# A change to a kernel

A Trainium2 kernel in raw Bass. Each change is traced through the code before it is run; then its result is given, and at the end why.

## The inputs

From the reference program:

~~~python
D_MODEL = 2048
BATCH = 1
SEQ = 512
DEPTH = 1
DEC_BATCH = 8
DEC_SEQ = 1
PAST_LEN = 2048
PAGE_SIZE = 128
D_ATT = D_MODEL // 2
D_LRU = D_MODEL - D_ATT
HEAD_DIM = 128
N_ATT_HEADS = D_ATT // HEAD_DIM
N_LRU_BLOCKS = 8
LRU_BLOCK = D_LRU // N_LRU_BLOCKS
CONV_W = 4
LRU_C = 8.0
D_FF = 4 * D_MODEL
Q_BLOCK = 128
D_IN_COLS = 3 * D_ATT + N_ATT_HEADS + 2 * D_LRU
EPS = 1e-6
NEG_INF = -1e30
kernel_name = 'hymba_rglru_fox_decode_step'
~~~

The reference program's inputs, by name, type and shape:

~~~text
x_prompt: float32 [1, 512, 2048]
x_sample: float32 [8, 1, 2048]
cache_k: float32 [1, 160, 128, 8, 128]
cache_v: float32 [1, 160, 128, 8, 128]
cache_logf: float32 [1, 160, 128, 8]
state_conv: float32 [1, 8, 3, 1024]
state_h: float32 [1, 8, 1024]
page_table: int32 [8, 16]
g_mix: float32 [1, 2048]
w_in: float32 [1, 2048, 5128]
b_f: float32 [1, 8]
w_conv: float32 [1, 4, 1024]
b_conv: float32 [1, 1024]
w_gate_a: float32 [1, 8, 128, 128]
b_gate_a: float32 [1, 1024]
w_gate_x: float32 [1, 8, 128, 128]
b_gate_x: float32 [1, 1024]
lru_lambda: float32 [1, 1024]
g_att_out: float32 [1, 1024]
g_lru_out: float32 [1, 1024]
w_out: float32 [1, 2048, 2048]
g_ffn: float32 [1, 2048]
w_up: float32 [1, 2048, 8192]
w_down: float32 [1, 8192, 2048]
g_final: float32 [2048]
~~~

## The kernel

This version passes the check below. Parts that the changes do not touch are left out, as marked.

~~~python
from contextlib import ExitStack
import concourse.bass as bass
from concourse import mybir
F32 = mybir.dt.float32
F32R = mybir.dt.float32r
I32 = mybir.dt.int32
U32 = mybir.dt.uint32
ALU = mybir.AluOpType
ACT = mybir.ActivationFunctionType
AX = mybir.AxisListType
RED = bass.bass_isa.ReduceOp
P = 128
# ... lines 13 to 15 left out
def hymba_step(nc, x_prompt, x_sample, cache_k, cache_v, cache_logf, state_conv, state_h, page_table,
# ... lines 17 to 20 left out
    SEQ, D = x_prompt.shape[1], x_prompt.shape[2]
    NB = x_sample.shape[0]
    T = SEQ + NB
    HT = T // 2
    HB = SEQ - HT
    KD = D // P
    NH, HD = cache_k.shape[3], cache_k.shape[4]
    DA = NH * HD
    NL = (D - DA) // P
    NPG = page_table.shape[1]
    FF = w_up.shape[2]
    CW = w_conv.shape[1]
    TT = SEQ // P
# ... lines 34 to 38 left out
    NHH = NH // 2
    VQ = P // NHH
# ... lines 41 to 48 left out
    U_Q, U_L = 1, 1 + NH
# ... lines 50 to 56 left out
    OPS = UPS + DOWNS
    SLOT = tuple(i % 3 for i in range(UPS)) + (2, 0, 1, 2, 1, 0, 1, 2)
# ... lines 59 to 69 left out
    xT_spill = nc.dram_tensor("xT_spill", [P, KD, T], F32, kind="Internal").ap()
    with ExitStack() as ctx:
        def sb(name, shape, dt=F32, scope=ctx):
            return scope.enter_context(nc.sbuf_tensor(name, shape, dt))
# ... lines 74 to 79 stand in the diff
        sb("WH0_ring", [P, 1024], scope=tmp_scope)
        TMP0 = sb("TMP0", [P, 1024], scope=tmp_scope)
        sb("W_ring", [P, 3 * 1024], scope=tmp_scope)
        TMP1 = sb("TMP1", [P, 1024], scope=tmp_scope)
        TMP = [TMP0, TMP1]
# ... lines 85 to 91 stand in the diff
        XH = sb("XH", [P, KD, T], F32R, x_scope)
        XLF = sb("XLF", [P, KD, T], scope=tmp_scope)
        tmp_scope.close()
        XL = sb("XL", [P, KD, T], F32R, x_scope)
# ... lines 96 to 102 stand in the diff
        CNEG = sb("CNEG", [P, NL], scope=loop_scope)
        H0 = sb("H0", [P, NL, NB], scope=loop_scope)
        CST = sb("CST", [P, NL, NB * (CW - 1)], scope=loop_scope)
        XT = sb("XT", [P, TT, D], scope=first_scope)
# ... lines 107 to 129 left out
        first_scope.close()
        KR = sb("KR", [P, NKS, NH * HD], scope=mix_scope)
        VR = sb("VR", [P, NVS, NH * HD], scope=mix_scope)
        PP = sb("PP", [P, NH, NPG], scope=mix_scope)
        VOS = sb("VOS", [P, 2, HD], scope=mix_scope)
# ... lines 135 to 141 stand in the diff
        ktok = qcur[:, :].rearrange("p (j d) -> p j d", j=TT)
# ... lines 143 to 148 stand in the diff
        SC = sb("SC", [P, NH, NPG], scope=mix_scope)
        SHF = sb("SHF", [P, NH, NPG], scope=mix_scope)
        KS = sb("KS", [P, NH, NB], scope=mix_scope)
        VS = sb("VS", [P, NH, NB], scope=mix_scope)
        MX = sb("MX", [P, NH, NB], scope=mix_scope)
        M8 = sb("M8", [P, NH], scope=mix_scope)
        MALL = sb("MALL", [P, NH], scope=mix_scope)
        MR = sb("MR", [NH, 1], scope=mix_scope)
        MD = sb("MD", [NH, NH], scope=mix_scope)
# ... lines 158 to 166 left out
        SSL, SSA, RSL, RSA, NMEAN, TA, TB = (kr[:, n * T:(n + 1) * T] for n in range(7))
# ... lines 168 to 199 left out
        tile_out = [sem(f"tile_out{s}") for s in range(2)]
        consts_ready, table_in, xs_in = sem("consts_ready"), sem("table_in"), sem("xs_in")
# ... lines 202 to 207 left out
        spilled = sem("spilled")
# ... lines 209 to 218 left out
        cum_ps, suf_ps, cum_ready = sem("cum_ps"), sem("suf_ps"), sem("cum_ready")
        logf_out, pgt_in = sem("logf_out"), sem("pgt_in")
        qcol_ready, qb_ps, qb_ready = sem("qcol_ready"), sem("qb_ps"), sem("qb_ready")
        k_full = [sem(f"k_full{s}") for s in range(NKS)]
        v_full = [sem(f"v_full{s}") for s in range(NVS)]
        vo_clear, vo_saved, vo_cols = sem("vo_clear"), sem("vo_saved"), sem("vo_cols")
        k_scored, v_used = sem("k_scored"), sem("v_used")
        dve_prod = sem("dve_prod")
        qdf_ready, s_done, nm_ready, exp_done = sem("qdf_ready"), sem("s_done"), sem("nm_ready"), sem("exp_done")
# ... lines 228 to 253 left out
        def at(n, half):
            return n % 2, n // 2 + half
        def out_of_banks(t):
            return [(tile_out[0], (t + 1) // 2), (tile_out[1], t // 2)]
# ... lines 258 to 260 left out
        def one(i):
            return bass.ds(i, 1)
# ... lines 263 to 285 left out
        def slot_free(c, i):
            if isinstance(c, int) and c == 0 and i < UPS + 3:
                return tile_done, T_F + (3, 3, 4)[i - UPS]
            prev = max(n for n in range(i - OPS, i) if SLOT[n % OPS] == SLOT[i])
# ... lines 290 to 317 left out
        def _(sp):
# ... lines 319 to 347 left out
            sp.dma_start(xT_spill, A[:, :, :]).then_inc(spilled, 16)
# ... lines 349 to 361 left out
            sp.wait_ge(cum_ready, 3)
# ... lines 363 to 368 left out
            def step(i, head, prev, nxt, older=True):
# ... lines 370 to 372 left out
                for q in range(4):
# ... lines 374 to 380 left out
                    if head and q == 1:
                        if prev:
                            sp.wait_ge(gates_ps, i)
                        sp.dma_start(GW[:, 0, :], w_gate_a[0, one(i), :, :].rearrange("a p c -> p (a c)")).then_inc(gw_full, 16)
                        sp.dma_start(GW[:, 1, :], w_gate_x[0, one(i), :, :].rearrange("a p c -> p (a c)")).then_inc(gw_full, 16)
# ... lines 386 to 475 left out
            sp.wait_ge(k_out, NH * 16)
            sp.wait_ge(v_out, NH * 16)
        @block.gpsimd
# ... lines 479 to 487 stand in the diff
            pool.wait_ge(x_t, KD)
            pool.wait_ge(xs_t, 1)
            pool.wait_ge(ss0_ready, 1)
            pool.affine_select(out=low[:, :], in_=ones[:, :], compare_op=ALU.is_gt, fill=0.0, base=0,
                               pattern=[[-1, P]], channel_multiplier=1).then_inc(masks_ready, 1)
            pool.affine_select(out=tri[:, :], in_=ones[:, :], compare_op=ALU.is_ge, fill=0.0, base=0,
# ... lines 494 to 496 left out
            pool.affine_select(out=later_v, in_=low[:, :].rearrange("p (b n) -> p b n", b=NB), compare_op=ALU.is_gt,
                               fill=0.0, base=NPG, pattern=[[NPG, NB], [0, NPG]], channel_multiplier=-1)\
# ... lines 499 to 504 left out
            def load_keys(i, b):
                g = pool.value_load(PGT[0:1, one(i * NPG + b)], min_val=0, max_val=cache_k.shape[1] - 1)
                pool.dma_start(KR[:, b % NKS, :], k_pages[one(g), :, :].rearrange("a p f -> p (a f)")).then_inc(k_full[b % NKS], 16)
            def square_sum(n):
# ... lines 509 to 511 left out
                dst, w = (SSL, T) if n < NH else (SSA, SEQ)
                pool.tensor_tensor(dst[:, 0:w], dst[:, 0:w], NSQ[n % 2][:, 0:w], ALU.add).then_inc(nsq_used, 1)
# ... lines 514 to 532 left out
            pool.wait_ge(cum_ready, 3)
# ... lines 534 to 543 left out
            def accumulate(n, j0=0):
                with pool.Fori(j0, KD // 2 if n or j0 else KD // 2 - 2) as j:
                    for s in range(2):
# ... lines 547 to 549 left out
                        pool.tensor_tensor(ACC[:, :], ACC[:, :], SQ[:, s, :], ALU.add).then_inc(acc_used, 1)
# ... lines 551 to 565 left out
        def _(act):
            def split_hi(n, half, tiles=None, peeled=False):
# ... lines 568 to 571 left out
                nc.scalar.activation(WH[slot][:, :], RAW[:, slot, :], ACT.Copy).then_inc(hi_done, 1)
# ... lines 573 to 583 left out
            def head_square(n):
# ... lines 585 to 588 left out
                nc.scalar.activation(NSQ[n % 2][:, 0:w], A[:, k, 0:w], ACT.Square).then_inc(nsq_ready, 1)
            def lru_out(u):
                for m in range(2):
# ... lines 592 to 597 left out
                    nc.scalar.activation(A[:, k, :].rearrange("p (c t) -> p c t", c=2), pair_view(slot), ACT.Copy)\
                        .then_inc(tile_out[slot], 1)
# ... lines 600 to 616 left out
            nc.scalar.activation(PRM[:, :], PS[:, 7, 0:P], ACT.Copy).then_inc(table_ready, 1)
# ... lines 618 to 626 left out
            nc.scalar.activation(RS0[:, SEQ:T], PS[:, 6, KD * NB:(KD + 1) * NB], ACT.Copy).then_inc(rs0_ready, 1)
            split_hi(1, 0, peeled=True)
            for k in range(KD):
                act.wait_ge(xn_ready, k + 1)
                nc.scalar.activation(XH[:, k, :], XN0[:, k % 2, :], ACT.Copy).then_inc(xh_ready, 1)
            def query_out(n, half, k):
                slot = tile_wait(n, half)
                nc.scalar.activation(A[:, one(k), :].rearrange("p a (c t) -> p (a c) t", c=2),
                                     pair_view(slot), ACT.Copy).then_inc(tile_out[slot], 1)
            split_hi(U_Q + 1, 0)
            act.wait_ge(spilled, 16)
# ... lines 638 to 646 left out
            for g in range(2):
                act.wait_ge(past_t, g + 1)
                nc.scalar.activation(LT[:, 4 * g:4 * g + 4, :], PS[:, 4 + g, :], ACT.Copy).then_inc(past_ready, 1)
            split_hi(U_L - 1, 0)
            query_out(U_L - 2, 0, NH - 2)
            for g in range(2):
                act.wait_ge(suf_ps, g + 1)
                nc.scalar.activation(SUF[:, 4 * g:4 * g + 4, :, :], PS[:, 4 + g, :].rearrange("p (h b n) -> p h b n", h=4, b=NB),
                                     ACT.Copy).then_inc(cum_ready, 1)
            act.wait_ge(cum_ps, 1)
            nc.scalar.activation(FT[:, :, :], PS[:, 6, 0:TT * NH].rearrange("p (j h) -> p j h", j=TT), ACT.Copy,
# ... lines 658 to 663 stand in the diff
                ba, bx = PRM[:, one(R_BA + h)], PRM[:, one(R_BX + h)]
                nc.scalar.activation(PR[:, 0:SEQ], PS[:, 4, :], ACT.Sigmoid, bias=ba)
                nc.scalar.activation(PR[:, SEQ:T], PS[:, 6, 0:NB], ACT.Sigmoid, bias=ba)
                nc.scalar.activation(PR[:, T:T + SEQ], PS[:, 5, :], ACT.Sigmoid, bias=bx)
# ... lines 668 to 670 left out
                nc.scalar.activation(PT[:, 0:T], PR[:, 0:T], ACT.Tanh, scale=CPOS[:, one(h)])
                nc.scalar.activation(PR[:, 0:T], PR[:, 0:T], ACT.Exp, scale=CNEG[:, one(h)]).then_inc(decay_done, 1)
                between()
                act.wait_ge(ratio_ready, h + 1)
                nc.scalar.activation(PT[:, 0:T], PT[:, 0:T], ACT.Sqrt).then_inc(root_done, 1)
# ... lines 676 to 686 left out
            def transposed(h):
                for n, (c0, c1, bank) in enumerate(((0, 512, 4), (512, 896, 5), (896, 1280, 6))):
                    act.wait_ge(pt_ps, 3 * h + n + 1)
                    nc.scalar.activation(PT[:, c0:c1], PS[:, bank, 0:c1 - c0], ACT.Copy).then_inc(pt_ready, 1)
# ... lines 691 to 694 left out
            def values_out(h):
                act.wait_ge(v_used, NPG * (h + 1))
                nc.scalar.activation(VOS[:, :, :], VO.rearrange("p (a d) -> p a d", a=2), ACT.Copy).then_inc(vo_saved, 1)
            def values_in_place(h):
                act.wait_ge(vo_cols, h + 1)
                nc.scalar.activation(PVS[:, :, h] if isinstance(h, int) else PVS[:, :, one(h)].rearrange("p h a -> p (h a)"),
                                     VO_COLS, ACT.Copy).then_inc(pvs_ready, 1)
            def rows_out(full, dst, samples, i):
                nc.scalar.activation(dst[:, 0:HT], PS[:, 2 * full, 0:HT], ACT.Copy)
                nc.scalar.activation(dst[:, HT:SEQ], PS[:, 2 * full + 1, 0:HB], ACT.Copy)
                nc.scalar.activation(samples[:, one(i), :].rearrange("p a b -> p (a b)"), PS[:, 2 * full + 1, HB:HT], ACT.Copy)\
                    .then_inc(tile_out[full], 1)
            def step(i, head, prev, older=True, final=False):
                def broadcast_query():
                    if head:
                        act.wait_ge(qb_ps, i + 1)
# ... lines 711 to 722 left out
                if head:
                    slot = tile_wait(U_L, 2 * i)
# ... lines 725 to 729 left out
                if head:
                    if prev:
                        act.wait_ge(s_done, i)
# ... lines 733 to 739 left out
                if head:
                    rows_out(tile_wait(U_L + 1, 2 * i), vT, VS, i)
# ... lines 742 to 744 left out
                if head:
                    slot = tile_wait(U_L + 2, 2 * i)
# ... lines 747 to 751 left out
                    nc.scalar.activation(XW[:, W3 + SEQ:].rearrange("p (b j) -> p b j", j=CW)[:, :, W3],
                                         PS[:, 2 * slot + 1, HB:HT], ACT.Copy).then_inc(tile_out[slot], 1)
# ... lines 754 to 769 left out
                    slot = tile_wait(U_L + 3, 2 * i)
                    nc.scalar.activation(PT[:, T:2 * T].rearrange("p (a t) -> p a t", a=2), pair_view(slot),
                                         ACT.Gelu_apprx_tanh).then_inc(tile_out[slot], 1)
# ... lines 773 to 821 left out
            nc.scalar.activation(XH[:, 0:NH, SEQ:T], MG, ACT.Copy).then_inc(sample_hi, 1)
# ... lines 823 to 827 left out
            nc.scalar.activation(VROW.rearrange("p (a n) -> p a n", a=2), PS[0:NB, 6:8, :], ACT.Copy).then_inc(tail_ready, 1)
            lru_out(7)
            out_hi(9)
            def square_out(k):
                act.wait_ge(a_final, k + 1)
                act.wait_ge(acc_used, KD + k + 1)
                nc.scalar.activation(SQ[:, k % 2, :], A[:, k, :], ACT.Square).then_inc(acc_sq, 1)
# ... lines 835 to 837 left out
            for u in range(CH):
                if u < CH - 1:
                    out_hi(CH + u + 2)
                for a in (2 * u, 2 * u + 1):
                    act.wait_ge(x_final, a + 1)
                    act.wait_ge(acc_used, a + 1)
                    nc.scalar.activation(SQ[:, a % 2, :], A[:, OUT_ORDER[a], :], ACT.Square).then_inc(acc_sq, 1)
# ... lines 845 to 849 left out
            def ring_hi(c, i):
# ... lines 851 to 856 left out
                nc.scalar.activation(RING_H[SLOT[i]], RB[b], ACT.Copy).then_inc(f_hi, 1)
            def squares(n, sl):
# ... lines 859 to 861 left out
                nc.scalar.activation(HH[:, n, sl], hf[:, n, sl], ACT.Copy).then_inc(h_ready, 1)
# ... lines 863 to 879 left out
            def up_pair(c, j):
# ... lines 881 to 886 left out
                nc.scalar.activation(hf[:, 2 * j + 1, half[0]], PS[:, 0, 0:HT], ACT.Copy).then_inc(c_first, 1)
# ... lines 888 to 896 left out
            def down(c, first=False):
                if not first:
                    hidden_21(c, 1)
                for d in range(DOWNS - 1):
# ... lines 901 to 903 left out
                    if first and d == 4:
                        act.wait_ge(t_raw, 3)
                        nc.scalar.activation(XH[:, 0:KB, HT:T], XLF[:, 0:KB, HT:T], ACT.Copy).then_inc(t_hi, 1)
                ring_hi(c + 1, 1)
            def combined_hi(g):
                act.wait_ge(t_raw, g + 1)
                ks = slice(4 * g, 4 * g + 4)
                for n, s in enumerate((1.0, -1.0, -1.0)):
                    nc.scalar.activation(TH[n][:, ks, :], TF[n][:, ks, :], ACT.Copy, scale=s).then_inc(t_hi, 1)
            for n in range(CF):
# ... lines 914 to 918 left out
                nc.scalar.activation(hf[:, n, :].rearrange("p (a t) -> p a t", a=2), pair_view(slot), ACT.Relu).then_inc(tile_out[slot], 1)
# ... lines 920 to 934 left out
            def ys_rows(k):
                bank = 6 + k % 4 // 2
                act.wait_ge(y_t, k + 4)
                nc.scalar.activation(YS[:, k * P:(k + 2) * P], PS[0:NB, bank, 0:2 * P], ACT.Copy).then_inc(ys_ready[bank - 6], 1)
# ... lines 939 to 959 left out
            for j in range(2):
                nc.scalar.activation(YT[:, j, :], YT[:, j, :], ACT.Copy, scale=RK[:, j:j + 1]).then_inc(y_scaled[0], 1)
            nc.scalar.activation(YS[:, :], YS[:, :], ACT.Copy, scale=RK[0:NB, TT:TT + 1]).then_inc(y_scaled[0], 1)
        @block.vector
        def _(dve):
# ... lines 965 to 982 left out
            def inverse_root(g, y, m, banks, tiles):
                dve.wait_ge(root_ready, g)
                V.tensor_scalar(m.rearrange("p (a t) -> p a t", a=2), PS[:, banks:banks + 2, 0:HT], 1.0 / (P * tiles), EPS,
                                ALU.mult, ALU.add).then_inc(ms_read, 1)
                return inverse(y, m)
            def head_lo(k):
                dve.wait_ge(xh_ready, KD + (k + NH) % KD + 1)
                w = T if k >= NH else SEQ
                V.scalar_tensor_tensor(XL[:, k, 0:w], A[:, k, 0:w], PRM[:, R_GATT + k:R_GATT + k + 1],
                                       XH[:, k, 0:w].bitcast(F32), ALU.mult, ALU.subtract).then_inc(xl_ready, 1)
# ... lines 993 to 1002 left out
            V.tensor_scalar(MS0[:, :], MS0[:, :], 1.0 / D, EPS, ALU.mult, ALU.add).then_inc(ms0_ready, 1)
# ... lines 1004 to 1008 left out
            V.tensor_scalar(DGS[:, :], ident[0:NB, 0:NB], RK0[0:NB, TT:TT + 1], None, ALU.mult).then_inc(dg_ready, 1)
# ... lines 1010 to 1014 left out
            for k in range(0, KD, 2):
# ... lines 1016 to 1022 left out
                for n in (k, k + 1):
                    dve.wait_ge(xh_ready, n + 1)
                    V.tensor_tensor(XL[:, n, :], XN0[:, n % 2, :], XH[:, n, :].bitcast(F32), ALU.subtract).then_inc(xl_ready, 1)
# ... lines 1026 to 1029 left out
            V.tensor_scalar(YH[:, :].rearrange("p (a t) -> p a t", a=2), pair_view(slot)[0:NH], BF[:, 0:1], None, ALU.add)\
                .then_inc(tile_out[slot], 1)
# ... lines 1032 to 1055 left out
            V.scalar_tensor_tensor(LS[:, :, :], YF[:, :, :], 0.0, Z2[:, :, :], ALU.min, ALU.subtract).then_inc(logf_ready, 1)
# ... lines 1057 to 1062 left out
                .then_inc(state_ready, 1)
            dve.wait_ge(gather_in, 32)
            V.tensor_reduce(TOT[:, :], LG[:, :, :].rearrange("p k h -> p h k"), AX.X, ALU.add)
            dve.drain()
# ... lines 1067 to 1072 stand in the diff
                    split_lo(U_Q + 3 + s, j)
            dve.wait_ge(cum_ready, 3)
            V.memset(XW[:, 0:CW - 1], 0.0)
            def score(i, pages):
                for b in pages:
                    dve.wait_ge(k_full[b % NKS], 16 * (NPG // NKS * i + b // NKS + 1))
                    V.tensor_tensor(KR[:, b % NKS, :], KR[:, b % NKS, :], QB[:, :], ALU.mult).then_inc(dve_prod, 1)
                    dve.wait_ge(dve_prod, NPG * i + b + 1)
                    V.tensor_reduce(SC[:, :, b], KR[:, b % NKS, :].rearrange("p (h d) -> p h d", h=NH), AX.X, ALU.add)\
                        .then_inc(k_scored, 1)
            def denominators(h):
# ... lines 1084 to 1090 stand in the diff
                dve.wait_ge(decay_done, h + 1)
                V.tensor_tensor(U, R, R, ALU.mult)
                dve.drain()
                V.scalar_tensor_tensor(TH, U, 1.0, TH, ALU.add, ALU.mult).then_inc(ratio_ready, 1)
                meanwhile()
# ... lines 1096 to 1107 stand in the diff
            def conv(i):
                V.tensor_copy(XW[:, CW - 1 + SEQ:].rearrange("p (b j) -> p b j", j=CW)[:, :, 0:CW - 1],
                              CST[:, one(i), :].rearrange("p a (b j) -> p (a b) j", b=NB))
                dve.drain()
                dve.wait_ge(tile_out[1], at(U_L + 2, 2 * i)[1] + 1)
                tails = XW[:, CW - 1 + SEQ:].rearrange("p (b j) -> p b j", j=CW)
                for j in range(CW):
                    w = PRM[:, one(R_CONV + j * NL + i)]
                    for dst, src in ((XC[:, 0:SEQ], XW[:, j:j + SEQ]), (XC[:, SEQ:T], tails[:, :, j])):
# ... lines 1117 to 1124 left out
            def maximum(h):
# ... lines 1126 to 1128 left out
                V.tensor_scalar(MD[:, :], ident[0:NH, 0:NH], MR[:, 0:1], None, ALU.mult).then_inc(md_ready, 1)
            def shift(h, top, first=False):
                if not first:
                    dve.wait_ge(pp_ready, h)
                V.tensor_copy(MX[:, :, h] if isinstance(h, int) else MX[:, :, one(h)].rearrange("p h a -> p (h a)"), top)
                V.tensor_tensor(SHF[:, :, :], SC[:, :, :], top.unsqueeze(2).to_broadcast([P, NH, NPG]), ALU.subtract)\
                    .then_inc(shifted, 1)
            def step(i, head, prev, first=False, final=False):
# ... lines 1137 to 1155 stand in the diff
                if head:
                    score(i, range(2, 4))
                    split_lo(U_L + 2, 2 * i)
                if prev:
# ... lines 1160 to 1162 left out
                if prev:
# ... lines 1164 to 1176 left out
                if head:
# ... lines 1178 to 1183 left out
                    split_lo(U_L + 4, 2 * i)
                    if not prev:
                        score(i, range(12, 14))
                if head and not final:
                    last_scores(i)
            def last_scores(i):
                score(i, range(14, NPG))
                dve.drain()
# ... lines 1192 to 1200 stand in the diff
                dve.wait_ge(s_done, h + 1)
                for t in range(TT):
                    bank, c = S_AT[t]
                    V.tensor_reduce(NM[:, t:t + 1], PS[:, bank, c:c + (t + 1) * P], AX.X, ALU.max, negate=True)
# ... lines 1205 to 1218 left out
            step(NH - 1, True, True, final=True)
            prod, lfd, SN, DR, MM = mrg[0:5]
            E1, E2 = mrg[5:7]
            tmp = mrg[7]
            def heads_between():
                for k in range(NH + 4, KD - 1):
                    head_lo(k)
# ... lines 1226 to 1234 stand in the diff
            dve.wait_ge(mall_ready, 1)
            shift(NB - 1, MALL[:, :])
            denominators(NB - 1)
            normalized(NH - 1)
            split_lo(U_O + 3, 0)
            V.tensor_copy(QS, A[:, 0:NH, SEQ:T]).then_inc(queries_saved, 1)
# ... lines 1241 to 1264 left out
            V.tensor_tensor(E2, SN, MM, ALU.subtract).then_inc(merge_sub, 1)
# ... lines 1266 to 1279 left out
            V.tensor_tensor(MG, prod, PRM[:, R_GATT:R_GATT + NH].unsqueeze(2).to_broadcast([P, NH, NB]), ALU.mult).then_inc(merged, 1)
            V.tensor_tensor(MQ, prod, prod, ALU.mult)
            dve.drain()
            V.tensor_reduce(SSA[:, SEQ:T], MQ.rearrange("p h b -> p b h"), AX.X, ALU.add).then_inc(sample_ss, 1)
# ... lines 1284 to 1286 left out
            V.tensor_tensor(XL[:, 0:NH, SEQ:T], MG, XH[:, 0:NH, SEQ:T].bitcast(F32), ALU.subtract).then_inc(sample_lo, 1)
            def scaled(*tiles):
                for a in tiles:
                    k = OUT_ORDER[a]
                    slot, w = at(U_O + a, 0)
                    dve.wait_ge(tile_out[slot], w + 1)
                    V.tensor_tensor(A[:, k, :], A[:, k, :], RSL, ALU.mult)
                dve.drain()
                for a in tiles:
                    k = OUT_ORDER[a]
                    dve.wait_ge(xr_full[a % NXR], 16 * (a // NXR + 1))
                    V.tensor_tensor(A[:, k, :], A[:, k, :], XR[a % NXR], ALU.add).then_inc(xr_used, 1)
            def add_heads(u):
                for m, tmp_t in enumerate((TA, TB)):
                    slot = tile_wait(U_O + KD + 2 * u + m, 0)
                    V.tensor_tensor(tmp_t.rearrange("p (c t) -> p c t", c=2), pair_view(slot), RSA.rearrange("p (c t) -> p c t", c=2),
                                    ALU.mult).then_inc(tile_out[slot], 1)
                    dve.drain()
                    k = out_tile(u, m)
                    V.tensor_tensor(A[:, k, :], A[:, k, :], tmp_t, ALU.add).then_inc(x_final, 1)
            def ffn_lo(a):
                k = OUT_ORDER[a]
                dve.wait_ge(xh_ready, 2 * KD + a + 1)
                V.scalar_tensor_tensor(XL[:, k, :], A[:, k, :], PRM[:, R_GFFN + k:R_GFFN + k + 1], XH[:, k, :].bitcast(F32),
                                       ALU.mult, ALU.subtract).then_inc(xl_ready, 1)
# ... lines 1312 to 1325 left out
            def ring_lo(c, i):
                dve.wait_ge(f_hi, op_count(c, i) + 1)
                V.tensor_tensor(RING_L[SLOT[i]], RB[op_block(i)], RING_H[SLOT[i]].bitcast(F32), ALU.subtract).then_inc(f_lo, 1)
            def hidden_lo(c, n, sl, count):
                dve.wait_ge(h_ready, count)
                V.tensor_tensor(HL[:, n, sl], hf[:, n, sl], HH[:, n, sl].bitcast(F32), ALU.subtract).then_inc(hl_ready, 1)
# ... lines 1332 to 1336 left out
            def sum_1(c, j):
# ... lines 1338 to 1340 left out
                V.tensor_tensor(RB[b[1]], RB[b[1]], RB[b[2]], ALU.add).then_inc(f_sum, 1)
            def sum_2(c, j):
# ... lines 1343 to 1345 left out
                V.tensor_tensor(RB[b[1]], RB[b[1]], RB[b[0]], ALU.add).then_inc(f_sum, 1)
            def sum_3(c, j):
                b = BLOCKS[j]
                V.tensor_tensor(RB[b[2]], RB[b[2]], RB[b[0]], ALU.add).then_inc(f_sum, 1)
            def sum_4(c, j):
                b = BLOCKS[j]
                dve.wait_ge(f_lo, op_count(c, PROD * j + 3) + 1)
                V.tensor_tensor(RB[b[3]], RB[b[3]], RB[b[1]], ALU.add).then_inc(f_sum, 1)
            def combine(c, j, dst, src, bank, products_done):
                dve.wait_ge(up_done, up_count(c, PROD * j + products_done))
                V.tensor_tensor(dst, src, PS[:, bank, 0:HT], ALU.add).then_inc(combined_done, 1)
# ... lines 1357 to 1404 left out
            def down(c, first=False):
# ... lines 1406 to 1409 left out
                for d in range(DOWNS):
# ... lines 1411 to 1420 left out
                    if first and d == 5:
                        dve.wait_ge(t_hi, 7)
                        V.tensor_tensor(XL[:, 0:KB, HT:T], XLF[:, 0:KB, HT:T], XH[:, 0:KB, HT:T].bitcast(F32),
                                        ALU.subtract).then_inc(t_lo, 1)
# ... lines 1425 to 1452 left out
            def combined_lo(g):
                ks = slice(4 * g, 4 * g + 4)
                for n, s in enumerate((1.0, -1.0, -1.0)):
                    dve.wait_ge(t_hi, 3 * g + n + 1)
                    V.scalar_tensor_tensor(TL[n][:, ks, :], TF[n][:, ks, :], s, TH[n][:, ks, :].bitcast(F32),
                                           ALU.mult, ALU.subtract).then_inc(t_lo, 1)
# ... lines 1459 to 1469 left out
            for n in range(CF):
# ... lines 1471 to 1474 left out
                if n == 0:
                    dve.wait_ge(ss_done, 3)
                    V.tensor_scalar(RS[:, :].rearrange("p (a t) -> p a t", a=2), PS[:, 4:6, 0:HT], 1.0 / D, EPS,
                                    ALU.mult, ALU.add).then_inc(ms_read, 1)
# ... lines 1479 to 1522 left out
        def _(pe):
            mm = nc.tensor.matmul
# ... lines 1525 to 1539 left out
            def unit(n, half, tile, tile_half, insert={}, kts=range(KD), first=True, last=True, ready=None):
                slot, w = at(n, half)
                pair, tw = at(tile, tile_half)
                if first:
                    pe.wait_ge(lo_done, 2 * w + slot + 1)
                    if not (isinstance(tw, int) and tw == 0):
                        pe.wait_ge(tile_out[pair], tw)
# ... lines 1547 to 1553 left out
            def out_products(u, m, kts, insert={}, ready=None):
# ... lines 1555 to 1557 left out
                if kts[0] == k0:
                    pe.wait_ge(tile_out[pair], tw)
                last = kts[-1] == k0 + NH - 1
# ... lines 1561 to 1582 left out
            pe.wait_ge(consts_ready, 5)
# ... lines 1584 to 1587 left out
            for j in range(TT):
# ... lines 1589 to 1596 left out
                if j == 2:
                    pe.wait_ge(table_in, 16 * 10)
                    tr(PS[:, 7, 0:P], PRW[:, :], ident[:, :]).then_inc(table_t, 1)
# ... lines 1600 to 1603 left out
            mm(PS[:, 6, KD * NB:(KD + 1) * NB], ones[0:NB, :], DGS[:, :], start=True, stop=True).then_inc(rs0_ps, 1)
# ... lines 1605 to 1619 left out
            tr(PS[0:NB, 4, TT * NH:(TT + 1) * NH], YH[:, SEQ:T], ident[0:NH, 0:NH]).then_inc(logit_t, 1)
# ... lines 1621 to 1645 left out
            def values(h, b0):
                if b0 == 0:
                    pe.wait_ge(pp_ready, h + 1)
                    if isinstance(h, int) and h == 0:
                        pe.wait_ge(vo_clear, 1)
                    else:
                        pe.wait_ge(pvs_ready, h)
                for b in (b0, b0 + 1):
                    pe.wait_ge(v_full[b % NVS], 16 * (NPG // NVS * h + b // NVS + 1))
                    for n in range(NH):
                        half, m = n // NHH, n % NHH
                        ins = mm(PS[VQ * m:VQ * m + 1, 7, half * HD:(half + 1) * HD], PP[:, n, b:b + 1],
                                 VR[:, b % NVS, n * HD:(n + 1) * HD], start=b == 0 and half == 0, stop=b == NPG - 1,
                                 skip_group_check=True)
                    ins.then_inc(v_used, 1)
            def value_cols(h):
                pe.wait_ge(vo_saved, h + 1)
                for half in range(2):
# ... lines 1664 to 1678 stand in the diff
                for j in range(TT):
                    bank, c = PT_BANK[j]
                    for t in range(j, TT):
                        ins = tr(PS[:, bank, c + (t - j) * P:c + (t - j + 1) * P],
                                 PR[:, P_AT[t] + j * P:P_AT[t] + (j + 1) * P], ident[:, :])
# ... lines 1684 to 1719 left out
            def sample_rows():
                pe.wait_ge(ms_read, 2)
                for src, b0 in ((KS, 4), (VS, 6)):
                    for h in range(NH):
                        ins = tr(PS[0:NB, b0 + h // 4, (h % 4) * P:(h % 4 + 1) * P], src[:, h, :], ident[:, :])
                ins.then_inc(tail_t, 1)
            def step(i, head, prev, older=True, final=False):
                def queries():
# ... lines 1728 to 1736 stand in the diff
                    tr(MT_PS, M8[:, :], ident[:, :]).then_inc(mt_ps, 1)
                def max_all():
                    pe.wait_ge(md_ready, i)
                    mm(MAX_PS, ones[0:NH, :], MD[:, :], start=True, stop=True).then_inc(max_ps, 1)
# ... lines 1741 to 1747 left out
                def rows():
                    pe.wait_ge(tile_out[1], at(U_L, 2 * i)[1] + 1)
                    if prev:
                        pe.wait_ge(pt_ready, 3 * i)
                    for j in range(TT):
                        ins = tr(PS[:, 5, j * P:(j + 1) * P], kT[:, j * P:(j + 1) * P], ident[:, :])
                    ins.then_inc(ktr_ps, 1)
                    pe.wait_ge(tile_out[0], at(U_L + 1, 2 * i)[1] + 1)
                    for j in range(TT):
                        ins = tr(PS[:, 6, j * P:(j + 1) * P], vT[:, j * P:(j + 1) * P], ident[:, :])
# ... lines 1758 to 1764 stand in the diff
                    extra[0, 25] = max_all
                    extra[1, 5] = head_scores
                    extra[2, 7] = lambda: transpose_probs(i - 1)
                    extra[2, 19] = lambda: attend(i - 1)
                def places(q, n):
                    f = []
                    if prev and (q, n) in VALUES_AT:
# ... lines 1772 to 1777 left out
                for q in range(4):
                    insert = {n: places(q, n) for n in range(2 * KD)}
                    if final and q == 3:
                        unit(U_L + q, 2 * i, U_L + q, 2 * i, insert, kts=range(NH, KD), last=False).then_inc(xn_freed, 1)
# ... lines 1782 to 1799 left out
            pe.wait_ge(cum_ready, 3)
# ... lines 1801 to 1806 left out
            slot, w = at(U_O, 0)
            pe.wait_ge(lo_done, 2 * w + slot + 1)
            for k in range(NH, KD):
                for m in range(2):
                    out_products(0, m, [k], ready={0: (xl_ready, KD + k - NH + 1)})
                if k == NH + 1:
                    values(last_b - 1, 10)
# ... lines 1814 to 1820 stand in the diff
                         27: [lambda: values(last_b, 2)]})
            out_unit(3, {3: [lambda: values(last_b, 4)], 11: [lambda: values(last_b, 6)], 19: [lambda: values(last_b, 8)],
                         27: [lambda: values(last_b, 10)]})
# ... lines 1824 to 1846 left out
            BANK = (0, 1, 2, 0, 2, 1, 2)
            def up_pair(c, j):
                n = pair_count(c, j)
                for q in range(PROD):
# ... lines 1851 to 1875 left out
                    dst = PS[:, BANK[q], 0:HT]
# ... lines 1877 to 1892 left out
            def down(c):
                for d in range(DOWNS):
# ... lines 1895 to 1898 left out
                    if isinstance(c, int) and c == 0 and d == 1:
                        for p in range(2):
                            pe.wait_ge(tile_out[p], (T_F + CF - p + 1) // 2)
# ... lines 1902 to 1962 left out
            mm(PS[0:NB, 6, 2 * P + TT:2 * P + TT + 1], ACC[:, SEQ:T], ones[:, 0:1], start=True, stop=True).then_inc(ss_done, 1)
# ... lines 1964 to 1972 left out
    NB, S1 = a['x_sample'].shape[:2]
# ... lines 1974 to 1984 left out
~~~

## The check

Each version is built for the chip and then run in the instruction-level simulator with its race detector on. The run must end, and the outputs must be finite and agree with the reference within bounds. A version can fail by a data race, a semaphore race, a deadlock, NaN or inf, wrong values, a read of memory that it has not written, or a refusal by the build. The simulator fills memory that was never written with NaN and refuses most reads of bytes that still belong to an earlier tile. The race detector takes semaphore waits and drains, with what follows from them, as order. Queue order serves between TensorE's matmuls and transposes, except in the row-tile case below; on another engine it does not order a compute instruction's write after an earlier compute instruction's read, whatever the distance. It also counts as data races, when nothing orders them, two engines on one PSUM bank and 32-partition quadrant, reads included; two matmuls from different row tiles of one tiling mode into one bank and quadrant; and two Pool instructions in which different Q7 cores both read or both write the same 16 partitions, the cores being counted from each operand's start partition. A wait on an engine's compute instruction covers its earlier compute instructions. Most reads of SBUF or PSUM bytes last written under another tensor's name are refused, padding included.

## Change 1, to the kernel above

~~~diff
--- before.py
+++ after.py
@@ -74,6 +74,11 @@
         def sem(name):
             return ctx.enter_context(nc.semaphore(name))
         PS = ctx.enter_context(nc.psum_tensor("PS", [P, 8, 512], F32))
+        row_scope = ExitStack()
+        sb("A_heads", [P, KD - 2, T], scope=row_scope)
+        QROW = sb("QROW", [P, T], F32R, row_scope)
+        FROW = sb("FROW", [P, T], F32R, row_scope)
+        row_scope.close()
         A = sb("A", [P, KD, T])
         RAW = sb("RAW", [P, 2, 2048])
         tmp_scope = ExitStack()
@@ -85,7 +90,8 @@
         tmp_scope.close()
         WH = [sb(f"WH{s}", [P, 2048], F32R) for s in range(2)]
         WL = [sb(f"WL{s}", [P, 2048], F32R) for s in range(2)]
-        ident = sb("ident", [P, P])
+        ident_r = sb("ident_r", [P, P], F32R)
+        ident = ident_r[:, :].bitcast(F32)
         ones = sb("ones", [P, P])
         PRM = sb("PRM", [P, P])
         first_scope, mix_scope, ffn_scope, x_scope = ExitStack(), ExitStack(), ExitStack(), ExitStack()
@@ -96,7 +102,10 @@
         loop_scope = ExitStack()
         PGT = sb("PGT", [1, NB * NPG], I32, loop_scope)
         SUF = sb("SUF", [P, NH, NB, NPG], scope=loop_scope)
-        maskneg = sb("maskneg", [P, P], scope=loop_scope)
+        maskneg = sb("maskneg", [P, P], F32R, loop_scope)
+        SEL = sb("SEL", [P, 2, NH], scope=loop_scope)
+        SELQ = sb("SELQ", [P, 2], F32R, loop_scope)
+        SELF = sb("SELF", [P, 1], F32R, loop_scope)
         FT = sb("FT", [P, TT, NH], scope=loop_scope)
         LS = sb("LS", [P, TT + 2, NH], scope=loop_scope)
         CPOS = sb("CPOS", [P, NL], scope=loop_scope)
@@ -135,7 +144,6 @@
         DEN = sb("DEN", [P, NH, NB], scope=mix_scope)
         PVS = sb("PVS", [P, NH, NB], scope=mix_scope)
         QB = sb("QB", [P, NH * HD], scope=mix_scope)
-        QCOL = sb("QCOL", [P, NH], scope=mix_scope)
         GW = sb("GW", [P, 2, P], scope=mix_scope)
         qcur = sb("qcur", [P, SEQ], scope=mix_scope)
         kT = sb("kT", [P, SEQ], scope=mix_scope)
@@ -143,6 +151,8 @@
         vtok = sb("vtok", [P, TT, HD], scope=mix_scope)
         PR = sb("PR", [P, 1280], scope=mix_scope)
         vT = PR[:, 0:SEQ]
+        FLAST = sb("FLAST", [P, SEQ], F32R, tmp_scope)
+        tmp_scope.close()
         PT = sb("PT", [P, 1280], scope=mix_scope)
         XC = sb("XC", [P, T], scope=mix_scope)
         XW = sb("XW", [P, CW - 1 + SEQ + NB * CW], scope=mix_scope)
@@ -479,9 +489,9 @@
         def _(pool):
             pool.memset(ident[:, :], 0.0).then_inc(consts_ready, 1)
             pool.memset(ones[:, :], 1.0).then_inc(consts_ready, 1)
-            pool.memset(maskneg[:, :], 0.0).then_inc(consts_ready, 1)
+            pool.memset(maskneg[:, :].bitcast(F32), 0.0).then_inc(consts_ready, 1)
             pool.wait_ge(consts_ready, 3)
-            pool.affine_select(out=ident[:, :], in_=ident[:, :], compare_op=ALU.not_equal, fill=1.0, base=0,
+            pool.affine_select(out=ident_r[:, :], in_=ident_r[:, :], compare_op=ALU.not_equal, fill=1.0, base=0,
                                pattern=[[-1, P]], channel_multiplier=1).then_inc(consts_ready, 1)
             pool.affine_select(out=maskneg[:, :], in_=maskneg[:, :], compare_op=ALU.is_ge, fill=NEG, base=0,
                                pattern=[[-1, P]], channel_multiplier=1).then_inc(consts_ready, 1)
@@ -658,6 +668,13 @@
                                  scale=-1.0 / SCALE).then_inc(cum_ready, 1)
             split_hi(U_L, 0)
             query_out(U_L - 1, 0, NH - 1)
+            act.wait_ge(vo_clear, 1)
+            act.wait_ge(cum_ready, 4)
+            for r in range(0, P, VQ):
+                nc.scalar.activation(QROW[r:r + NH, 0:SEQ], PS[r:r + NH, 4, :], ACT.Copy)
+            for r in (0, VQ):
+                ins = nc.scalar.activation(FROW[r:r + NH, 0:SEQ], PS[r:r + NH, 6, :], ACT.Copy)
+            ins.then_inc(cum_ready, 1)
             act.wait_ge(state_ready, 2)
             def gates(h, after_sigmoids, between):
                 act.wait_ge(gates_ps, h + 1)
@@ -1067,6 +1084,11 @@
             dve.wait_ge(masks_ready, 3)
             V.tensor_tensor(MT[:, :, :], later[:, :].unsqueeze(1).to_broadcast([P, NH, P]),
                             TOT[:, :].unsqueeze(2).to_broadcast([P, NH, P]), ALU.mult).then_inc(tot_ready, 1)
+            dve.wait_ge(spilled, 16)
+            V.memset(QROW[:, :].bitcast(F32), 0.0)
+            V.memset(FROW[:, :].bitcast(F32), 0.0)
+            for n in range(2):
+                V.tensor_tensor(SEL[:, n, :], ident[:, 2 * VQ * n:2 * VQ * n + NH], ident[:, 2 * VQ * n + VQ:2 * VQ * n + VQ + NH], ALU.add)
             V.memset(VO, 0.0).then_inc(vo_clear, 1)
             with dve.Fori(0, NH // 2 - 1) as j:
                 for s in range(2):
@@ -1084,7 +1106,7 @@
                 dve.wait_ge(pp_ready, h + 1)
                 V.tensor_reduce(DEN[:, :, h] if isinstance(h, int) else DEN[:, :, one(h)].rearrange("p h a -> p (h a)"),
                                 PP[:, :, :], AX.X, ALU.add)
-            def recurrence(h, meanwhile):
+            def recurrence(h, meanwhile, final=False, last=False):
                 R, I, TH, U = PR[:, 0:T], PR[:, T:2 * T], PT[:, 0:T], XW[:, CW - 1:CW - 1 + T]
                 dve.wait_ge(sig_done, h + 1)
                 V.tensor_tensor(I, I, XC[:, :], ALU.mult)
@@ -1096,12 +1118,18 @@
                 dve.wait_ge(root_done, h + 1)
                 V.tensor_tensor(I, I, TH, ALU.mult)
                 dve.drain()
+                if last:
+                    V.tensor_copy(FLAST[:, :], FROW[:, 0:SEQ].bitcast(F32))
                 V.tensor_tensor_scan(XC[:, 0:SEQ], PR[:, 0:SEQ], PR[:, T:T + SEQ], 0.0, ALU.mult, ALU.add)
                 V.tensor_tensor(XC[:, SEQ:T], PR[:, SEQ:T], H0[:, one(h), :].rearrange("p a b -> p (a b)"), ALU.mult)
                 dve.drain()
                 V.tensor_tensor(XC[:, SEQ:T], XC[:, SEQ:T], PR[:, T + SEQ:2 * T], ALU.add)
                 dve.drain()
                 dve.wait_ge(tile_out[0], at(U_L + 3, 2 * h)[1] + 1)
+                if final:
+                    dve.wait_ge(qb_ps, NB)
+                if last:
+                    dve.wait_ge(s_done, NH - 1)
                 V.tensor_copy(HALL[:, :, one(h)].rearrange("p r a -> p (r a)"), XC[:, SEQ - 1:T])
                 V.tensor_tensor(A[:, one(NH + h), :].rearrange("p a t -> p (a t)"), XC[:, :], PT[:, T:2 * T], ALU.mult)\
                     .then_inc(lru_done, 1)
@@ -1137,19 +1165,22 @@
                 h = i - 1
                 if head:
                     if not prev:
+                        dve.wait_ge(cum_ready, 5)
+                        for r in (VQ, 3 * VQ):
+                            V.tensor_tensor(QROW[r:r + NH, 0:SEQ], PS[r:r + NH, 4, :], QROW[r:r + NH, 0:SEQ].bitcast(F32), ALU.subtract)
+                        V.tensor_tensor(FROW[VQ:VQ + NH, 0:SEQ], PS[VQ:VQ + NH, 6, :], FROW[VQ:VQ + NH, 0:SEQ].bitcast(F32),
+                                        ALU.subtract).then_inc(cum_ready, 1)
                         split_lo(U_L + 1, 0)
-                        for s, v in out_of_banks(U_L):
-                            dve.wait_ge(s, v)
-                    V.tensor_copy(QCOL[:, :], A[:, 0:NH, SEQ + i] if isinstance(i, int) else
-                                  A[:, 0:NH, one(SEQ + i)].rearrange("p h a -> p (h a)")).then_inc(qcol_ready, 1)
+                    V.tensor_copy(SELQ[:, :], SEL[:, :, i] if isinstance(i, int) else
+                                  SEL[:, :, one(i)].rearrange("p n a -> p (n a)")).then_inc(qcol_ready, 1)
                 if prev:
                     def meanwhile():
                         maximum(h)
                         split_lo(U_L + 1, 2 * i)
                         dve.wait_ge(max_ps, h + 1)
                         shift(h, MAX_PS, first)
-                    recurrence(h, meanwhile)
-                    diagonal(h)
+                    recurrence(h, meanwhile, final=final)
+                    next_query(h)
                 if head:
                     dve.wait_ge(qb_ready, i + 1)
                     score(i, range(0, 2))
@@ -1192,9 +1223,7 @@
                 V.tensor_tensor(SC[:, :, :], SC[:, :, :], SUF[:, :, one(i), :].rearrange("p h a n -> p h (a n)"), ALU.add)
                 dve.drain()
                 V.tensor_reduce(M8[:, :], SC[:, :, :], AX.X, ALU.max).then_inc(m8_ready, 1)
-            def diagonal(h):
-                V.tensor_tensor(PT[:, 0:SEQ].rearrange("p (j k) -> p j k", j=TT), ident[:, :].unsqueeze(1).to_broadcast([P, TT, P]),
-                                FT[:, :, one(h)].to_broadcast([P, TT, P]), ALU.mult)
+            def next_query(h):
                 dve.wait_ge(k_out, 16 * (h + 1))
                 V.tensor_copy(qcur[:, :], A[:, one(h), 0:SEQ].rearrange("p a t -> p (a t)")).then_inc(qdf_ready, 1)
             def row_maxima(h):
@@ -1226,9 +1255,9 @@
                 split_lo(U_O + 1, 0)
             for k in range(NH + 2, NH + 4):
                 head_lo(k)
-            recurrence(NH - 1, heads_between)
+            recurrence(NH - 1, heads_between, last=True)
             head_lo(KD - 1)
-            diagonal(NH - 1)
+            next_query(NH - 1)
             last_scores(NB - 1)
             split_lo(U_O + 2, 0)
             row_maxima(NH - 1)
@@ -1664,15 +1693,28 @@
                     ins = mm(VO_COLS[:, half * NHH:(half + 1) * NHH], VOS[:, half, :], ident[:, 0:P:VQ], start=half == 0, stop=True,
                              skip_group_check=True)
                 ins.then_inc(vo_cols, 1)
-            def scores(h):
+            def rows_of_all():
+                slot, w = at(U_L - 1, 0)
+                pe.wait_ge(tile_out[slot], w + 1)
+                for n in range(NH):
+                    for r in range(2):
+                        p = 2 * VQ * (n // 4) + VQ * r
+                        mm(PS[p:p + NH, 4, n % 4 * P:(n % 4 + 1) * P], A[:, n, SEQ:T], ident[:, :], start=True, stop=True,
+                           skip_group_check=True)
+                for j in range(TT):
+                    for r in range(2):
+                        ins = mm(PS[VQ * r:VQ * r + NH, 6, j * P:(j + 1) * P], FT[:, j, :], ident[:, :], start=True, stop=True,
+                                 skip_group_check=True)
+                ins.then_inc(cum_ready, 1)
+            def scores(h, last=False):
                 pe.wait_ge(qdf_ready, h + 1)
                 for t in range(TT):
                     bank, c = S_AT[t]
                     n = (t + 1) * P
                     dst = PS[:, bank, c:c + n]
                     mm(dst, qcur[:, t * P:(t + 1) * P], kT[:, 0:n], start=True, stop=False)
-                    mm(dst, ones[:, :], PT[:, 0:n], start=False, stop=False)
-                    ins = mm(dst[:, n - P:n], ident[:, :], maskneg[:, :], start=False, stop=True)
+                    mm(dst, SELF[:, 0:1].to_broadcast([P, P]), (FLAST if last else FROW)[:, 0:n], start=False, stop=False)
+                    ins = mm(dst[:, n - P:n], ident_r[:, :], maskneg[:, :], start=False, stop=True)
                 ins.then_inc(s_done, 1)
             def transpose_probs(h):
                 pe.wait_ge(p_norm, h + 1)
@@ -1728,9 +1770,10 @@
                     pe.wait_ge(qcol_ready, i + 1)
                     if prev:
                         pe.wait_ge(sig_done, i)
-                    for n in range(NH):
-                        ins = mm(PS[:, 4 + n // 4, n % 4 * P:(n % 4 + 1) * P], QCOL[:, n:n + 1].to_broadcast([P, P]), ident[:, :],
-                                 start=True, stop=True)
+                    else:
+                        pe.wait_ge(cum_ready, 6)
+                    for n in range(2):
+                        ins = mm(PS[:, 4 + n, :], SELQ[:, n:n + 1].to_broadcast([P, P]), QROW[:, 0:SEQ], start=True, stop=True)
                     ins.then_inc(qb_ps, 1)
                 def max_rows():
                     pe.wait_ge(m8_ready, i)
@@ -1758,7 +1801,9 @@
                     ins.then_inc(vtr_ps, 1)
                 extra = {}
                 if head:
-                    extra[0, 13] = queries
+                    if not prev:
+                        extra[0, 5] = rows_of_all
+                    extra[0, 13 if prev else 23] = queries
                     extra[3, 7] = rows
                 if prev:
                     extra[0, 15] = max_rows
@@ -1814,7 +1859,7 @@
                 if k == NH + 4:
                     values(last_b - 1, 12)
             def head_scores():
-                scores(h)
+                scores(h, last=True)
                 value_cols(last_b - 1)
             out_unit(1, {3: [lambda: values(last_b - 1, 14)], 13: [head_scores]})
             out_unit(2, {7: [lambda: transpose_probs(h)], 13: [lambda: values(last_b, 0)], 19: [lambda: attend(h)],
~~~

### Trace

1. The diff, hunk by hunk.
 - Allocation: `QROW` and `FROW` (F32R, [P, T]) are placed where A later lies, behind a `KD - 2`-tile spacer. `ident` becomes a bitcast view of `ident_r`. `maskneg` becomes F32R. `SEL`, `SELQ` and `SELF` are new in `loop_scope`. `QCOL` goes. `FLAST` is placed under the start of `PT`.
 - Pool: the memset and select of `ident` and `maskneg` use the new views.
 - ACT: waits `vo_clear` 1 and `cum_ready` 4, copies PS banks 4 and 6 into `QROW` and `FROW`, and raises `cum_ready`.
 - DVE prologue: waits `spilled`, clears both rows, builds `SEL`.
 - DVE `recurrence`: `FLAST` copy plus waits on `qb_ps` and `s_done`.
 - DVE `step`: low parts of the rows, `cum_ready` raised, `SELQ` copy instead of `QCOL`.
 - DVE `diagonal` becomes `next_query`; both calls follow.
 - PE: `rows_of_all`; `scores` with `SELF`; `queries` with two matmuls; the insertion places.

2. Do the rows fall on live tiles of A? Here KD = 16, NH = 8, T = 520. The spacer covers tiles 0 to 13, so `QROW` is tile 14 and `FROW` is tile 15. The old contents leave by `sp.dma_start(xT_spill, A[:, :, :]).then_inc(spilled, 16)`, and the DVE memsets follow `dve.wait_ge(spilled, 16)`. Queries occupy tiles 0 to 7. Tile 14 is written next by `recurrence(6)`, called in the step with `final=True`, after `dve.wait_ge(qb_ps, NB)`, which is 8: the last query matmul has finished. Tile 15 is written by `recurrence(7, last=True)` after `s_done` 7, so heads 0 to 6 have read `FROW`. Both writes are ordered.

3. Does the `cum_ready` count hold? ACT raises it for two SUF copies and one FT copy, giving 3. PE has `pe.wait_ge(cum_ready, 3)` before the loop, and `rows_of_all` makes 4. ACT waits 4 and its last `FROW` copy makes 5. DVE waits 5 and its last subtraction makes 6. `queries` waits 6 when `prev` is false. Each increment after the third follows a wait for the previous value, so no two can meet one wait in either order.

4. Can that chain lock? PE reaches `extra[0, 5]` inside unit U_L. ACT issues `split_hi(U_L, 0)` and `query_out(U_L - 1, 0, NH - 1)` before its wait for 4. DVE blocks at 5 before `split_lo(U_L + 1, 0)`, which serves the next unit, and the query insertion is at place 23 of this unit. The printed lines form no cycle.

5. Matmul geometry in `rows_of_all`: VQ = 128/4 = 32. For n = 0, p is 0 and 32; for n = 4 and n = 7, p is 64 and 96. Each output is 8 partitions by 128 columns, beginning on a quadrant. Repeated `start=True` clears written-bits, not data, as the Trainium skill states for a zero region, and nothing accumulates here, so earlier column groups survive. ACT then reads rows 0, 32, 64, 96, and DVE subtracts at 32 and 96 only after 5, so the two engines do not meet in bank 4 or 6 by these lines.

6. Are the rows wholly written before a 128-row contraction reads them? The two memsets cover all 128 partitions under the names `QROW` and `FROW`. ACT waits `vo_clear`, raised by a later DVE instruction, which covers the memsets. `SEL` is ordered to its reader by the same chain through 5. It holds `ident` column n plus column n + 32, then n + 64 plus n + 96, which picks high plus low. The selection matches the layout.

7. `SELQ` is overwritten per step. `qcol_ready` orders its write before `queries`, and the next copy lies after `qb_ready` i + 1, waited before `score`; whether `qb_ready` follows `qb_ps` rests partly on left-out lines, though ACT's printed `act.wait_ge(qb_ps, i + 1)` precedes it. No overlap appears.

8. `FLAST` occupies the first 512 columns of `PT`. In `recurrence` it is written after the product that reads `TH` = PT[:, 0:520] and the drain. The later read is PT[:, 520:1040], untouched. `next_query` raises `qdf_ready` afterwards on the same engine, so PE's wait covers the copy. ACT's `transposed` overwrites the columns only after the probabilities, hence after the scores.

9. New operands of `scores`: `mm(dst, SELF[:, 0:1].to_broadcast([P, P]), (FLAST if last else FROW)[:, 0:n], ...)`. `FROW` and `FLAST` are accounted for, and `ident_r` and `maskneg` come from Pool. Who writes `SELF`? Its declaration is `SELF = sb("SELF", [P, 1], F32R, loop_scope)`. The step hunk writes only `SELQ`. The prologue writes `QROW`, `FROW` and `SEL`. `next_query(h)` has just the `k_out` wait and the copy into `qcur`, with `qdf_ready` on that copy; the removed `diagonal` had written the decay operand in `PT` there, and nothing takes its place.

10. Could a left-out line write it? The left-out lines are ones the change does not touch, and the name is new with this change, so none can name `SELF`. A write under another tensor's name over the same bytes would itself make the read refused.

11. First trip: in the step with i = 1, `next_query(0)` raises `qdf_ready` to 1, `scores(0)` passes, and the second matmul of t = 0 takes all 128 partitions of `SELF`. The bytes either were never written, so they hold NaN, or still belong to an earlier tensor. All eight heads do the same.

12. Weighed: the row placement, the counter chain, the bank rows and the `FLAST` overlay close by printed waits. A refusal by the builder over the F32 clears of F32R rows cannot be settled from the skill, which does not say. The unwritten `SELF` is met on every schedule at the first score matmul. The forecast is a read of memory never written under that name.

Verdict before the run: it reads memory that it has not written, or goes out of bounds (chance of passing: 4 in 100).

### Result

The version read memory that it had not written, or went out of bounds.

~~~text
RuntimeError: Attempt to read data for sbuf tensor SELF (id: 30) accessed memory that's uninitialized
~~~

## Trying a fix

Steps 9 and 11 found this: the tensor SELF (id: 30) in the message is the selector that `scores` broadcasts, and nothing fills it. `next_query(h)` must supply `SEL` column h of plane 0, matching `FROW` rows h and h + 32, before `qdf_ready` rises.

~~~diff
--- before.py
+++ after.py
@@ -1226,4 +1226,5 @@
             def next_query(h):
                 dve.wait_ge(k_out, 16 * (h + 1))
+                V.tensor_copy(SELF[:, :], SEL[:, 0, one(h)])
                 V.tensor_copy(qcur[:, :], A[:, one(h), 0:SEQ].rearrange("p a t -> p (a t)")).then_inc(qdf_ready, 1)
             def row_maxima(h):
~~~

The copy precedes the increment on the same engine, so the wait in `scores` covers it, for looped and last heads alike. It adds no count and no space. Overwriting `SELF` is ordered after the previous head's scores by the same waits that guard `qcur`. `SEL` carries both the high and the low row of the head. The remaining risk is a second fault in the `FROW`, `FLAST` or tile 15 reuse that the stop hid. Chance of passing: 84 in 100.

The patched version passed the check.

The run confirms that filling `SELF` ends the failure and that the `FROW`, `FLAST` and tile reuse hid no second fault under this check; the patched version was not run on a chip. The patch cures the fault, adds no wait and gives up no part of the change. The single patched line serves both calls of `next_query`, and the printed lines show no other selector left unwritten. For the looped heads, the claim that the overwrite of `SELF` follows the previous head's scores rests on calls in left-out lines; the pass agrees with it. For the last head, `dve.wait_ge(s_done, NH - 1)` is printed.

## Why change 1 failed

The check and the message set the rule: most reads of bytes never written under a tensor's name are refused, this matmul's read of `SELF` among them. Before the change the same matmul took `ones`, set by a Pool memset, and `PT`, filled by `diagonal` ahead of `qdf_ready`. By the code a chip would be harmed too (not run): the decay term would be weighted by leftover SBUF contents.

The trace in hindsight. Step 9 decided it, by asking who writes `SELF`; step 10 closed the left-out lines by the name being new. One remark in step 9, that of the removed `diagonal` operand in `PT` "nothing takes its place", holds only of the body of `next_query`. As the matmul's moving operand, `FROW`, or `FLAST` for the last head, takes that place and is written; the missing data is in `SELF`, which replaced `ones`. Its remark that the step hunk "writes only `SELQ`" is also too narrow: that hunk writes the low rows of `QROW` and `FROW` too, as step 1 lists, but still not `SELF`. Step 11 left open NaN or an earlier tensor's bytes; the message says uninitialized. Step 12's doubt about F32 clears of F32R rows is settled: the build accepted them, and the patched version keeps them. Steps 4 and 7 rested partly on left-out lines; the patched version keeps those chains and passes.

To carry over. When a change swaps a constant matmul operand such as `ones` for a newly declared selector, find the instruction that writes that very name and what orders it before the matmul; a written sibling like `SELQ` does not serve.
